# A change to a kernel

A Trainium2 kernel in Tile. Each change is traced through the code before it is run; then its result is given, and at the end why.

## The inputs

From the reference program:

~~~python
D_MODEL = 1024
BATCH = 1
SEQ = 2048
DEPTH = 1
D_MIX = D_MODEL
GLA_WIDTH = D_MIX // 2
GLA_HEADS = 4
GLA_DK = GLA_WIDTH // 2 // GLA_HEADS
GLA_DV = GLA_WIDTH // GLA_HEADS
GLA_RANK = 16
GLA_TAU = 16.0
GLA_CHUNK = 64
DSA_WIDTH = D_MIX - GLA_WIDTH
DSA_HEADS = 8
DSA_DH = DSA_WIDTH // DSA_HEADS
DSA_PATTERN = ((128, 1), (512, 4), (2048, 16))
DSA_BLOCK = 128
REL_BUCKETS = 32
REL_MAX_DIST = 2048
D_FF = 4 * D_MODEL
EPS = 1e-6
NEG = -1e30
IN_SPLITS = (
    GLA_HEADS * GLA_DK,
    GLA_HEADS * GLA_DK,
    GLA_WIDTH,
    GLA_WIDTH,
    GLA_RANK,
    DSA_WIDTH,
    DSA_WIDTH,
    DSA_WIDTH,
)
D_IN = sum(IN_SPLITS)
kernel_name = "hymba_gla_dilated_swa_block"
_drawn_inputs = setup_inputs
def setup_inputs(seed: int = 0) -> dict:
    key = jax.random.key(seed)
    ks = jax.random.split(key, 16)
    f32 = jnp.float32
    nrm = lambda k, shape, scale: jax.random.normal(k, shape, f32) * scale
    return {
        "x": jax.random.normal(ks[0], (BATCH, SEQ, D_MODEL), f32),
        "attn_norm_g": 1.0 + nrm(ks[1], (DEPTH, D_MODEL), 0.02),
        "w_in": nrm(ks[2], (DEPTH, D_MODEL, D_IN), D_MODEL ** -0.5),
        "gla_gate_w2": nrm(ks[3], (DEPTH, GLA_RANK, GLA_HEADS * GLA_DK), GLA_RANK ** -0.5),
        "gla_gate_b": nrm(ks[4], (DEPTH, GLA_HEADS * GLA_DK), 0.1),
        "gla_norm_g": 1.0 + nrm(ks[5], (DEPTH, GLA_WIDTH), 0.02),
        "rel_bias": nrm(ks[6], (REL_BUCKETS, DSA_HEADS), 0.1),
        "w_out": nrm(ks[7], (DEPTH, D_MIX, D_MODEL), D_MIX ** -0.5),
        "mlp_norm_g": 1.0 + nrm(ks[8], (DEPTH, D_MODEL), 0.02),
        "w_ff1": nrm(ks[9], (DEPTH, D_MODEL, D_FF), D_MODEL ** -0.5),
        "w_ff2": nrm(ks[10], (DEPTH, D_FF, D_MODEL), D_FF ** -0.5),
        "final_norm_g": 1.0 + nrm(ks[11], (D_MODEL,), 0.02),
    }
def setup_inputs(seed=0):
    import zlib
    import numpy as np
    out = dict(_drawn_inputs(seed))
    spreads = {}
    factors = {'attn_norm_g': 2.97,
     'gla_gate_b': 3.05,
     'gla_norm_g': 6.558,
     'rel_bias': 6.869,
     'mlp_norm_g': 10.689,
     'final_norm_g': 7.989}
    for name, (base, spread) in spreads.items():
        noise = np.random.default_rng([zlib.crc32(name.encode()), seed]).standard_normal(out[name].shape)
        drawn = base * np.exp(spread * noise) if base else spread * noise
        out[name] = __import__('jax').numpy.asarray(drawn.astype(out[name].dtype))
    for name, factor in factors.items():
        out[name] = (out[name] * factor).astype(out[name].dtype)
    return out
~~~

## The kernel

This version passes the check below. Parts that the changes do not touch are left out, as marked.

~~~python
import math
from contextlib import ExitStack
import numpy as np
import concourse.bass as bass
import concourse.tile as tile
from concourse import mybir
from concourse.masks import make_identity
F32 = mybir.dt.float32
FR = mybir.dt.float32r
I32 = mybir.dt.int32
AF = mybir.ActivationFunctionType
OP = mybir.AluOpType
AX = mybir.AxisListType
S = 2048
D = 1024
NT = S // 128
HT = NT // 2
CH = D // 128
FF = 4096
EPS = 1e-6
BIG = 3e38
NEG = 1e30
GQ, GK, GV, GR, DQ, DK, DV = 0, 256, 512, 1024, 1552, 2064, 2576
DIL = (1, 4, 16)
SLOT = 2112
AHEAD, LAG = 3, 2
OTHER = [7, 9, 10, 11, 12, 13] + [14 * k + n for k in (1, 2, 3) for n in (0, 8, 10, 11, 12, 13)]
G0, GE = 8, 56
BANKS = {"a": 2, "c": 3, "d": 2, "o": 1}
SUMS = """14 = a00 + a02
# ... lines 31 to 57 left out
SUMS = [line.split() for line in SUMS.splitlines()]
EARLY, LATE = 5, 12
SINGLE = {0: "a10", 1: "a13", 2: "a32", 22: "a01"}
PRODUCTS = """1 . =00 +01 | +11
# ... lines 62 to 86 left out
def _product(line):
    left, right = line.split("|")
    sign, chained, *parts = left.split()
    read = lambda w: (w[0], int(w[1]), int(w[2]))
    return float(sign), chained == "c", [read(w) for w in parts], [read(w) for w in right.split()]
PRODUCTS = [_product(line) for line in PRODUCTS.splitlines()]
NPH = len(PRODUCTS)
RESIDUAL = {(0, 1): 5, (3, 0): 6, (0, 0): 7, (1, 0): 8, (3, 1): 9, (2, 1): 10, (1, 1): 11, (2, 0): 14}
MADE = [int(w[0]) for w in SUMS if w[0][0] != "t"]
AT = {p: i for i, p in enumerate(MADE + list(SINGLE))}
def emit(tc, a, stop=99):
    nc = tc.nc
    V, A, G, T, SP = nc.vector, nc.scalar, nc.gpsimd, nc.tensor, nc.sync
    es = ExitStack()
    const = es.enter_context(tc.tile_pool(name="const", bufs=1))
    up = es.enter_context(tc.tile_pool(name="up", bufs=1))
    psum = es.enter_context(tc.tile_pool(name="psum", bufs=1, space=bass.MemoryType.PSUM))
    dram = es.enter_context(tc.tile_pool(name="dram", bufs=1, space=bass.MemoryType.DRAM))
    def ps(tag):
        return psum.tile([128, 512], F32, name="ps_" + tag, tag=tag, bufs=BANKS[tag])
    def slot(name, dt=F32, n=SLOT):
        return up.tile([128, SLOT], dt, name=name, tag="u", bufs=25)[:, :n]
    def view(t, shape):
        n = int(np.prod(shape))
        names = "abcd"[:len(shape)]
        return t[:, :n].rearrange(f"p ({' '.join(names)}) -> p {' '.join(names)}", **dict(zip(names, shape)))
    def bcast_row(ap, n):
        return bass.AP(tensor=ap.tensor, offset=ap.offset, ap=[[0, 128], [1, n]])
    def mm3(out, sh, sl, mh, ml, first, last, **kw):
        T.matmul(out, sh, mh, start=first, stop=False, **kw)
        T.matmul(out, sl, mh, start=False, stop=False, **kw)
        T.matmul(out, sh, ml, start=False, stop=last, **kw)
    def token_rows(ap, c, row, width=D):
        return bass.AP(tensor=ap.tensor, offset=ap.offset + c * 128 * row,
                       ap=[[row, 16], [16 * row, 8], [1, width]])
    A.preload_act_table_set("natural_log_exp_and_others")
    ident = const.tile([128, 128], F32, name="ident")
    make_identity(nc, ident)
    perm = const.tile([128, 128], F32, name="perm")
# ... lines 126 to 128 left out
    pair = const.tile([128, 2], F32, name="pair")
# ... lines 130 to 132 left out
    stats = const.tile([128, 48], F32, name="stats")
    gn = stats[:, 44:]
    stat_at = [0]
    def stat(n=1):
        if stat_at[0] + n > 44:
            stat_at[0] = 0
        s = stats[:, stat_at[0]:stat_at[0] + n]
        stat_at[0] += n
        return s
    def rstd_of(ssq, width, n=1, bias=eps):
        r = stat(n)
        A.activation(r, ssq, AF.Ln, bias=bias, scale=1.0 / width)
        A.activation(r, r, AF.Exp, scale=-0.5)
        return r
    def normed(src, dst, g):
        ss = stat()
        A.activation(dst, src, AF.Square, accum_out=ss)
        r = rstd_of(ss, D)
        V.scalar_tensor_tensor(dst, src, r, g, op0=OP.mult, op1=OP.mult)
    def split_transposed(src, dst, tags="cd"):
        for q in range(2):
            pv = view(ps(tags[q]), (4, 128))
            for k in range(4):
                T.transpose(pv[:, k, :], src[:, (4 * q + k) * 128:(4 * q + k + 1) * 128], ident)
            oh, ol = dst(q)
            A.activation(oh, pv, AF.Copy)
            V.tensor_tensor(ol, pv, oh.bitcast(F32), op=OP.subtract)
    def T_slots(name, n):
        return [[[view(slot(f"{name}{b}{q}{i}", FR), (4, 512)) for i in range(2)] for q in range(2)] for b in range(n)]
    def T_of(m, t):
        return lambda q: [m[t // 4][q][i][:, :, t % 4 * 128:t % 4 * 128 + 128] for i in range(2)]
    def T_at(m, c, b, cols=slice(0, 512)):
        return [m[b][c // 4][i][:, c % 4, cols] for i in range(2)]
    def log_sigmoid(e, p):
        A.activation(e, p, AF.Abs)
        A.activation(e, e, AF.Exp, scale=-1.0)
        A.activation(e, e, AF.Ln, bias=1.0)
        V.scalar_tensor_tensor(e, p, 0.0, e, op0=OP.min, op1=OP.subtract)
    gqD = dram.tile([2, 128, S], F32, name="gqD")
    gkD = dram.tile([2, 128, S], F32, name="gkD")
    gvD = dram.tile([S, 512], F32, name="gvD")
    srD = dram.tile([S, 512], F32, name="srD")
    glD = dram.tile([S, 256], F32, name="glD")
    qD = [dram.tile([128, 2, S], F32, name=f"qD{p}") for p in range(4)]
    kD = [dram.tile([128, 2, S], F32, name=f"kD{p}") for p in range(4)]
    vD = dram.tile([S, 512], F32, name="vD")
    vN = dram.tile([S, 512], F32, name="vN")
    boD = [[dram.tile([S, 132], F32, name=f"boD{p}_{b}") for b in range(2)] for p in range(4)]
    mixD = dram.tile([S, D], F32, name="mixD")
    hD = dram.tile([S, D], F32, name="hD")
    hTD = dram.tile([2, 7, 128, 4, 512], F32, name="hTD")
    actD = dram.tile([NPH, 128, 8, 2, 256], F32, name="actD")
    rowD = dram.tile([8, 3, 384], F32, name="rowD")
    rbD = [dram.tile([8, 128, 384], F32, name=f"rbD{d}") for d in range(3)]
    x2 = a["x"].rearrange("o s d -> (o s) d")
    misc = slot("misc", FR)
    gB = misc[:, :D].bitcast(F32)
    w2b, w2raw = misc[:, D + 512:D + 768], misc[:50, D + 768:D + 1024]
    gTs = [misc[:, D + 768 + 128 * i:D + 896 + 128 * i] for i in range(2)]
    small = const.tile([128, 96], F32, name="small")
    lows = [misc[:, 2 * D:2 * D + 50], small[:, :50].bitcast(FR)]
    GP = 1056
    xp, bp, acc = slot("xp"), slot("bp"), [slot("acc") for _ in range(3)]
# ... lines 196 to 198 left out
    def stage():
        stg_at[0] = (stg_at[0] + 1) % 4
        return stg_ring[:, stg_at[0]]
    groups = [("dv", DV, 256), ("gr", GR, 264), ("dq", DQ, 128), ("dk", DK, 128), ("dq", DQ + 256, 128),
              ("dk", DK + 256, 128), ("gq", GQ, 128), ("gk", GK, 128), ("gv", GV, 256)]
    NG = len(groups)
    scales = {"dq": -0.125, "gq": 0.125}
    order, linked = (1, 2, 5, 6, 3, 7, 4), (1, 2, 6, 5, 7, 3, 4)
    chained = lambda g: groups[g % NG][2] == 128
    jobs = [(g, j) for g in range(2 * NG) for j in (linked if chained(g) else order)]
    swapped = [False, False]
    for g in range(2, 2 * NG):
# ... lines 211 to 213 left out
    raws = [view(t, (2, 4, 264)) for t in raw_slots]
    combs = [slot("wcomb", FR) for _ in range(3)]
    TF = {j: [slot(f"tb{j}", FR) for _ in range(2 if j < 7 else 1)] for j in order}
    xt = slot("xt")
    TF[7].append(slot("wcomb", FR))
    TB = {j: [view(t, (4, 512)) for t in TF[j]] for j in order}
    xs = [t[:, D * q:D * q + D] for t in (xp, bp) for q in range(2)] + [c22[:, :D], last[:, :D]]
    xs += [xt[:, D * q:D * q + D] for q in range(2)]
    gD, wD = dram.tile([1, D], F32, name="gD"), dram.tile([17, 256], F32, name="wD")
    nTD = dram.tile([7, 128, 4, 512], F32, name="nTD")
    def raw_of(g, n):
        w = groups[g % NG][2]
        if w > 128:
            return raws[n][:, :, :, :w]
        return view(raw_slots[n][:, GP * (g % NG % 2):], (2, 4, 128))
    def load_w(g, n, k):
        if g < 2 * NG:
            _, c0, w = groups[g % NG]
            (SP if g < 2 or chained(g) else G).dma_start(raw_of(g, n)[:, k], w_in[:, 4 * k:4 * k + 4, c0 + n * w:c0 + n * w + w])
    def comb(at, w):
        t = view(combs[at % 3], (2, 4, max(w, 256)))
        return [t[:, q, :, :w] for q in range(2)]
# ... lines 236 to 239 left out
        kind, _, w = groups[g % NG]
# ... lines 241 to 268 left out
    FREE = {}
    for g in range(2 * NG):
        if not chained(g):
            FREE[g] = {5: [(0, 0)], 3: [(0, 1)], 4: [(1, 1)], 7: [(1, 0)]}
            if chained(g + 1):
# ... lines 274 to 276 left out
        else:
            FREE[g] = {1: [(0, 0)], 2: [(1, 0)], 3: [(0, 1)], 4: [(1, 1)]}
        for j in order:
            FREE[g].setdefault(j, [])
    def gate(glow, t):
        gT, l = gTs[t % 2], lows[t % 2]
        hi = bass.AP(tensor=l.tensor, offset=l.offset, ap=[*l.ap[:1], [33, 2], [1, 16]])
        A.activation(hi, glow[:, None, :].to_broadcast([128, 2, 16]), AF.Copy)
        V.tensor_tensor(l[:, 17:33], glow, l[:, 0:16].bitcast(F32), op=OP.subtract)
        pt = ps("d")
        T.transpose(pt[:50, :128], l.bitcast(F32), ident)
        V.tensor_copy(gT[:50], pt[:50, :128])
        gated.append(t)
    def gate_product(t):
        gT = gTs[t % 2]
        pg = ps("d")[:, :256]
        T.matmul(pg, gT, w2b, start=True, stop=True)
        e = stage()[:, :256]
        log_sigmoid(e, pg)
        SP.dma_start(glD[t * 128:t * 128 + 128], e)
    def outputs(g):
        if g == 0:
            return c11, c12, c21, CX
        return (c11, c22, c21, c12) if swapped[g] else (c11, c12, c21, c22)
    by_rows = lambda v: v.rearrange("p (c i r) -> p c r i", c=4, i=8)
    def finish(g, n, k, i, q=None):
# ... lines 303 to 305 left out
        if w == 128:
# ... lines 307 to 310 left out
            pr = (c0 - (DQ if kind == "dq" else DK)) // 128 + n
            lo, hi = c[:, :512], c[:, 512:1024].bitcast(FR)
            if q is None:
                q = lo
# ... lines 315 to 338 left out
    banks, held, behind, gated = [0], {}, [], []
    def bank():
        banks[0] += 1
        return ps("acao"[banks[0] % 4])
    first_w = [[combs[1], TF[7][1]], [combs[0], combs[2]]]
    def prep_block(n, k):
        w = view(first_w[n][k], (2, 4, 256))
        split(w[:, 0], w[:, 1], raws[n][:, k, :, :256])
    def block(n, k, t):
        i, e = t % 4, t % 2
        if k == e == 0:
            held["first", n, t] = bank()
        q = held["first", n, t - e][:, 256 * e:256 * e + 256]
        B = TB[((1, 2), (4, 3))[t // 4][k]]
        W = view(first_w[n][k], (2, 4, 256))
        tk = slice(i * 128, i * 128 + 128)
        for c in range(4):
            mm3(q, B[0][:, c, tk], B[1][:, c, tk], W[:, 0, c], W[:, 1, c], k == c == 0, k == 1 and c == 3)
    def taken(n, t):
        i = t % 4
        A.activation(outputs(0)[2 * n + t // 4][:, 256 * i:256 * i + 512], held["first", n, t], AF.Copy)
        for m in (i, i + 1):
            finish(0, n, t // 4, m)
    def product(at, i):
        g, j = jobs[at]
        kind, _, w = groups[g % NG]
# ... lines 365 to 370 left out
        B, W = TB[j], comb(at, w)
# ... lines 372 to 393 left out
            def done(*which, q=None):
                for t in range(i - e, i + 1):
                    for n, k in which:
                        finish(g, n, k, t, q)
# ... lines 398 to 448 left out
    def spread_bias(d, h):
        row = rowD[h:, d]
        tc.keep_in_program_order(
            SP.dma_start(rbD[d][h:h + 2].rearrange("h p n -> p h n"),
                         bass.AP(tensor=row.tensor, offset=row.offset, ap=[[0, 128], [3 * 384, 2], [1, 384]])))
    def split(hi, lo, src):
        A.activation(hi, src, AF.Copy)
        V.tensor_tensor(lo, src, hi.bitcast(F32), op=OP.subtract)
    def x_load(t, dst):
        SP.dma_start(dst, x2[t * 128:t * 128 + 128])
    X = {}
    def x_stat(t):
        ss = stat()
        A.activation(c12[:, :D], xs[t], AF.Square, accum_out=ss)
        r, X[t] = stat(), stat()
        V.tensor_scalar(r, ss, 1.0 / D, EPS, op0=OP.mult, op1=OP.add)
        G.tensor_tensor(X[t], r, mhalf, op=OP.pow)
    def x_scale(t, cs=slice(0, D)):
        V.scalar_tensor_tensor(xs[t][:, cs], xs[t][:, cs], X[t], CX[:, cs], op0=OP.mult, op1=OP.mult)
    def transposed(xt, last=None, pin=False, by=ident):
        out = []
        for q in range(2):
            pv = view(ps("cd"[q]), (4, 128))
            for k in range(4):
                of = xt[:, (4 * q + k) * 128:(4 * q + k + 1) * 128]
                ins = T.transpose(pv[:, k, :], last if last is not None and 4 * q + k == 7 else of, by)
                if pin and q + k == 0:
                    tc.keep_in_program_order(ins)
            out.append(pv)
        return out
    def parts(j, i):
        return [v[:, :, i * 128:i * 128 + 128] for v in TB[j]]
    def kept(t, pv):
        for q in range(2):
            A.activation(view(xs[t][:, 512 * q:], (4, 128)), pv[q], AF.Copy)
    def first_half(t, pv):
        i = t % 4
        if t < 4:
            split(*parts(1, i), pv[0])
            split(*parts(2, i), pv[1])
            return
        t1, t2 = [view(xs[t][:, 512 * q:], (4, 128)) for q in range(2)]
        split(*parts(4, i), pv[0])
        split(*parts(3, i), pv[1])
        V.tensor_tensor(t1, pv[0], view(xs[i], (4, 128)), op=OP.subtract)
        V.tensor_tensor(t2, pv[1], t1, op=OP.subtract)
    def sum_parts(i):
        for q in range(2):
            split(*parts(5 + q, i), view(xs[i + 4][:, 512 * q:], (4, 128)))
    def sixth_sum(i):
        b21, t2 = [view(xs[k][:, 512:], (4, 128)) for k in (i, i + 4)]
        V.tensor_tensor(b21, b21, t2, op=OP.subtract)
    def last_sums(i):
        b11, t2 = view(xs[i], (4, 128)), view(xs[i + 4][:, 512:], (4, 128))
        V.tensor_tensor(b11, t2, b11, op=OP.subtract)
# ... lines 504 to 531 left out
    def pin(ins, h):
        if h == 0:
            tc.keep_in_program_order(ins)
    def load_head(h):
        pr, hh = divmod(h, 2)
        t = pairs[h] = [slot("qs", FR, S)]
        pin(SP.dma_start(t[0].bitcast(F32), qD[pr][64 * hh:64 * hh + 64].rearrange("r d s -> (r d) s")), h)
        yield
        for part in range(2):
            t.append(slot(f"k{part + 1}", FR, S))
            rows = kD[pr][64 * hh:64 * hh + 64, part]
            pin(SP.dma_start(t[-1].bitcast(F32), bass.AP(tensor=rows.tensor, offset=rows.offset,
                                                         ap=[[2 * S, 64], [0, 2], [1, S]])), h)
            yield
    def reload(n):
        j, cs = order[n // 2], slice(1024 * (n % 2), 1024 * (n % 2) + 1024)
        t = (xp, bp)[n // 2 % 2][:, cs]
        SP.dma_start(t, nTD[j - 1].rearrange("p c s -> p (c s)")[:, cs])
        def rest():
            hi, lo = [v[:, cs] for v in TF[j]]
            tc.keep_in_program_order(A.activation(hi, t, AF.Copy))
            V.tensor_tensor(lo, t, hi.bitcast(F32), op=OP.subtract)
            if n + 4 < 14:
                back.append(reload(n + 4))
        return rest
# ... lines 557 to 581 left out
        def turned(t):
            return transposed(xs[t], by=perm)
        def both(n, t):
            for k in range(2):
                block(n, k, t)
# ... lines 587 to 686 left out
    wsD = {j: dram.tile([2, 128, 2, 2, 512], F32, name=f"wsD{j}") for j in (1, 12)}
    def split_wo():
        raw, pieces = view(slot("wsum"), (2, D)), view(slot("wsplit", FR), (2, 2, 512))
        for c in range(2):
            G.dma_start(raw[:, c], wo[:, c])
# ... lines 692 to 705 left out
    for at in range(7, len(jobs)):
        g = jobs[at][0]
        prep(at + 2)
        if at in (7 * NG - 7, 7 * NG - 6):
            back.extend(reload(2 * (at - 7 * NG + 7) + k) for k in range(2))
        for i in range(4 if groups[g % NG][2] > 128 else 1):
            ready = gated[:]
# ... lines 713 to 722 left out
        if at in OTHER:
# ... lines 724 to 731 left out
        if at in (len(jobs) - 13, len(jobs) - 10, len(jobs) - 9):
            next(heads)
        if at in (7 * NG + 3, 7 * NG + 5):
# ... lines 735 to 773 left out
    def pack_q(h, br, part):
        if part == 0:
            packed[h, br] = slot("qp", FR, S)
        src, dst = pairs[h][0], packed[h, br]
        if br == 1:
            dst = dst[:, 512 * part:512 * part + 512].rearrange("e (r i) -> e i r", r=4)
            src = src[:, 512 * part:512 * part + 512].rearrange("e (i r) -> e i r", r=4)
        else:
            dst = dst.rearrange("e (r i) -> e r i", r=16)[:, 4 * part:4 * part + 4]
            src = src.rearrange("e (i r) -> e r i", r=16)[:, 4 * part:4 * part + 4]
        G.tensor_copy(dst, src)
    def windows(br, n):
        step = (1, 4, 1)[br]
        if br == 2:
            return n, [0]
        return (n, [0]) if n < step else (n - step, [0, 1])
    def k_cols(t, br, first, n):
        if br == 0:
            return t[:, 128 * first:128 * first + 128 * n]
        if br == 1:
            b, r = divmod(first, 4)
            return t.rearrange("p (x r i) -> p r x i", r=4, i=8)[:, r, 16 * b:16 * b + 16 * n, :]
        return t.rearrange("p (x r i) -> p r x i", r=16, i=8)[:, first]
    turn = [0]
    ring = {}
    def work(name):
        i = ring.get(name, 0)
        ring[name] = (i + 1) % 4
        return ring[name + "s"][:, i]
    class Unit:
        def __init__(self, b, ns):
            self.b, self.ns = b, ns
            self.blocks = []
        def scores(self):
# ... lines 808 to 810 left out
            O = self.b.O
# ... lines 812 to 850 left out
        def values(self):
            hh = self.b.h % 2
            cols = slice(hh * 65, hh * 65 + 65)
            for i, (_, n, blk, first, last) in enumerate(self.blocks):
                if n % 4 == 0 and first:
                    self.b.opsum = view(ps("a"), (4, 65))
                T.matmul(self.b.opsum[:, n % 4], self.pt[:, i * 128:i * 128 + 128], self.b.v[:, blk, cols],
                         start=first, stop=last)
                if n % 4 == 3 and last:
                    V.tensor_copy(self.b.O[:, n - 3:n + 1, cols], self.b.opsum)
                yield
    class Branch:
        pass
    def store_branch(pr, br, O, half=1):
        dst = boD[pr][br - 1]
        if br == 1:
            bs = slice(2 * half, 2 * half + 2)
            issue_later(2 - half, dst.rearrange("(b p r) n -> p b (r n)", b=4, r=4)[:, bs],
                        O.rearrange("p (b r) n -> p b (r n)", b=4)[:, bs])
        else:
            issue_later(3, dst.rearrange("(p r) n -> p (r n)", r=16), O.rearrange("p r n -> p (r n)"))
    def combine_load(pr, half):
        ts, u = slice(8 * half, 8 * half + 8), slot("cmb")
        R = [view(u[:, 1056 * b:], (8, 132)) for b in range(2)]
        for b in range(2):
            SP.dma_start(R[b], boD[pr][b].rearrange("(t p) n -> p t n", p=128)[:, ts])
        return R
    def combine(pr, t0, n, loaded, X):
        ts = slice(t0, t0 + n)
        R = [outs[pr, 0][:, ts], *[r[:, t0 % 8:t0 % 8 + n] for r in loaded]]
        at = (small if t0 < 8 else gst["small"])[:, t0 // 4 % 2 * 48 if n == 4 else 0:]
        E, Z, M = view(at, (3, n, 2)), view(at[:, 6 * n:], (2, n, 2)), view(at[:, 10 * n:], (n, 2))
        nm = [r[:, :, 130:132] for r in R]
        den = [r[:, :, 0:130:129] for r in R]
        W = X if pr == 3 else G
# ... lines 886 to 915 left out
    def issue_later(n, *args):
        due.append((clock[0] + n, args))
    def issue(now):
        clock[0] = now
        for x in [x for x in due if x[0] <= now]:
            due.remove(x)
            SP.dma_start(*x[1])
# ... lines 923 to 949 left out
    def gla_load(t):
        if t < NT:
            tk = slice(t * 128, t * 128 + 128)
            SP.dma_start(gst["g"][t % 2], glD[tk])
            SP.dma_start(gst["gq"], gqD.rearrange("j p s -> p j s")[:, :, tk])
            SP.dma_start(gst["gk"], gkD.rearrange("j p s -> p j s")[:, :, tk])
    def gla_load_v(t):
        if t < NT:
            tk = slice(t * 128, t * 128 + 128)
            SP.dma_start(gst["gv"][t % 2], gvD[tk])
            SP.dma_start(gst["sr"][t % 2], srD[tk])
# ... lines 961 to 973 left out
    def gla_scores(t):
        em, pa = gst["em"][t % 2], view(ps("o"), (4, 128))
        for j in range(2):
            T.matmul(pa[:, 2 * j:2 * j + 2], em[:, j], gst["eq"][t % 2][:, j], start=True, stop=True)
        V.copy_predicated(gst["AT"], gst["cm"][:, None, :].to_broadcast([128, 4, 128]), pa)
# ... lines 979 to 1035 left out
    WO, WB = {}, {}
    def block_view(j, c):
        if (j, c // 2) not in WB:
            WB[j, c // 2] = view(slot(f"wb{j}", FR), (2, 2, 512))
        return [WB[j, c // 2][:, c % 2, i] for i in range(2)]
    def load_parts(j, h):
        t = slot(f"wb{j}", FR, 2048)
        WB[j, h] = view(t, (2, 2, 512))
        SP.dma_start(t.bitcast(F32), wsD[j][h].rearrange("p c i n -> p (c i n)"))
    def wo_part(j, c):
        if j in (2, 3):
            return [WO[c][:, i, 512 * (j - 2):512 * (j - 2) + 512] for i in range(2)]
        return block_view(j, c)
    def load_wo(c):
        if isinstance(c, tuple):
            load_parts(*c)
        else:
            raw = slot("woraw")[:, :D]
            SP.dma_start(raw, wo[:, c])
            w = WO[c - 4] = view(slot("wo", FR), (2, D))
            split(w[:, 0], w[:, 1], raw)
    wtD = dram.tile([4, 128, 2 * D], F32, name="wtD")
# ... lines 1058 to 1071 left out
    def mix_wo(c):
        raw = slot("wtraw")
        for k in range(2):
            SP.dma_start(raw[:, D * k:D * k + D], wtD[c, :, D * k:D * k + D])
        for k, j in ((1, 5), (3, 6), (2, 4), (0, 7)):
            split(*block_view(j, c), raw[:, 512 * k:512 * k + 512])
# ... lines 1078 to 1087 left out
    def alternate(*streams):
        streams = list(streams)
        while streams:
            for x in list(streams):
                if next(x, streams) is streams:
                    streams.remove(x)
    def before(b):
        pr, hh = divmod(b.h, 2)
        if (pr, b.br) not in outs:
            outs[pr, b.br] = view(slot(f"O{b.br}"), (NT, 132))
        b.head, b.O = pairs[b.h], outs[pr, b.br]
    def after(b):
        pr, hh = divmod(b.h, 2)
        if hh and b.br:
            store_branch(pr, b.br, b.O)
        if hh and pr < 3:
            vs[pr + 1, b.br] = load_v(pr + 1, b.br, lambda n, *f: at_unit(clock[0] + AHEAD + 1 + 2 * n, *f))
    units = []
    plan = {}
    def at_unit(n, *f):
        plan.setdefault(n, []).append(f)
    got, running = {}, {}
    def combine_at(pr, t0, n, at, steps):
        if at is not None:
            at_unit(at + AHEAD, lambda: got.update({(pr, t0 // 8): combine_load(pr, t0 // 8)}))
        def step():
            if (pr, t0) not in running:
                running[pr, t0] = combine(pr, t0, n, got[pr, t0 // 8], V if pr == 3 and t0 % 8 else G)
            next(running[pr, t0], None)
        for k in steps:
            at_unit(k + AHEAD, step)
    for pr in range(4):
# ... lines 1120 to 1122 left out
        for hh, br in seq:
# ... lines 1124 to 1140 left out
            elif hh:
                for n in range(0, NT, 4):
                    for w in (was, b):
                        units.extend(Unit(w, range(n + k, n + k + 2)) for k in (0, 2))
                for n, at in ((0, 8), (4, 15), (8, 14), (12, 18)):
                    combine_at(3, n, 4, first + 5 + n // 8 if n % 8 == 0 else None, [first + at + k for k in range(4)])
            was = b
    NU = len(units)
# ... lines 1149 to 1179 left out
    for _ in gla:
# ... lines 1181 to 1190 left out
    hb4 = [view(bb[:, 512 * q:], (4, 128)) for q in range(4)]
    rb, TF, TB = [], {}, {}
    norms = []
    def store_T(t, *which):
        half, i = t // HT, t % 4
        for j, q in which:
            SP.dma_start(hTD[half, j - 1][:, :, i * 128:i * 128 + 128], hb4[q] if isinstance(q, int) else q)
    def norm_row(h, t):
        ss = stat()
        A.activation(scr, h, AF.Square, accum_out=ss)
        r = rstd_of(ss, D)
        V.scalar_tensor_tensor(h, h, r, gM, op0=OP.mult, op1=OP.mult)
        k = t % HT // 4
        for q in range(2):
            pv = view(ps("c"), (4, 128))
            for c in range(4):
                T.transpose(pv[:, c], h[:, (4 * q + c) * 128:(4 * q + c + 1) * 128], ident)
            A.activation(hb4[2 * k + q], pv, AF.Copy)
        store_T(t, *(((1, 0), (2, 1)) if k == 0 else ((3, 3),)))
    def norm_sums(t, x):
        b11, b21, b12, b22 = hb4
        t2, t4, t3 = [view(v, (4, 128)) for v in (x[:, 0, :512], x[:, 0, 512:], x[:, 1, :512])]
        V.tensor_tensor(b12, b12, b11, op=OP.subtract)
        V.tensor_tensor(t2, b22, b12, op=OP.subtract)
        V.tensor_tensor(t4, b21, t2, op=OP.subtract)
        V.tensor_tensor(t3, t2, b11, op=OP.subtract)
        store_T(t, (5, b12), (6, t2), (4, t4), (7, t3))
    turns = [0]
    def token_pieces(half, first, pace):
        parts_at = {}
        for n in range(14):
            parts_at.setdefault(first + n * pace // 100, []).append(n)
        piece = lambda n: rb[n // 2 % 2][:, 1024 * (n % 2):1024 * (n % 2) + 1024]
        def load(n):
            if n < 14:
                SP.dma_start(piece(n), hTD[half, order[n // 2] - 1][:, 2 * (n % 2):2 * (n % 2) + 2].rearrange("p c s -> p (c s)"))
        def step(at):
            if at == first - 4:
                while len(rb) < 2:
                    rb.append(slot("rb"))
                for n in range(4):
                    load(n)
            for n in parts_at.get(at, ()):
                j = order[n // 2]
                if j not in TF:
                    TF[j] = [slot(f"hb{j}", FR) for _ in range(2)]
                    TB[j] = [view(v, (4, 512)) for v in TF[j]]
                cs = slice(1024 * (n % 2), 1024 * (n % 2) + 1024)
                split(*[v[:, cs] for v in TF[j]], piece(n))
                load(n + 4)
        return step
    tiles = [8 * half + i + 4 * k for half in range(2) for i in range(4) for k in range(2)]
    mxs, xhs = {}, {}
    def load_mix(p):
        if p < 8:
            u = mxs[p] = view(slot("mx"), (2, D))
            for e in range(2):
                t = tiles[2 * p + e]
                to = D - 128 if t < 8 else D
                for cs in (slice(0, 512), slice(512, to)) if p == 0 else (slice(0, to),):
                    SP.dma_start(u[:, e, cs], mixD[t * 128:t * 128 + 128, cs])
    def load_x(p, pin=False):
        if p < 8:
            u = xhs[p] = view(slot("xh"), (2, D))
            for e in range(2):
                t = tiles[2 * p + e]
                ins = SP.dma_start(u[:, e], x2[t * 128:t * 128 + 128])
                if pin:
                    tc.keep_in_program_order(ins)
    def mix_block(p, e, q, tag):
        t = tiles[2 * p + e]
        pv = view(ps(tag), (4, 128))
        for k in range(4):
            of = mxs[p][:, e, (4 * q + k) * 128:(4 * q + k + 1) * 128]
            T.transpose(pv[:, k], outs[3, 0][:, t, 1:129] if t < 8 and 4 * q + k == 7 else of, ident)
        return pv
    w1 = a["w_ff1"].rearrange("o (c p) n -> p (o c) n", p=128)
    NP = FF // 256
    order = (1, 2, 6, 5, 7, 3, 4)
    apart = [(g, j) for g in range(2) for j in order]
    mixed = [(0, 1), (0, 2), (0, 6), (1, 1), (0, 5), (1, 2), (0, 7), (1, 6), (0, 3), (1, 5), (0, 4), (1, 7), (1, 3), (1, 4)]
    jobs1 = [(g + n, j) for g in range(0, 2 * NP, 2) for n, j in (mixed if g in (0, NP - 2, NP) else apart)]
    raw1, combs1, acc1 = [], [], []
    def load_w1(g, halves=(0, 1)):
        if g < 2 * NP:
            if len(raw1) < 2:
                raw1.append(view(slot("w1raw"), (CH, 256)))
            g0 = g % NP * 256
            for k in halves:
                G.dma_start(raw1[g % 2][:, 4 * k:4 * k + 4], w1[:, 4 * k:4 * k + 4, g0:g0 + 256])
    def prep1(at):
        if at >= len(jobs1):
            return
        g, j = jobs1[at]
        if not combs1:
            combs1.extend(view(c[:, 1024 * q:], (2, 4, 128)) for c in [slot("w1comb", FR) for _ in range(2)]
                          for q in range(2))
        r = raw1[g % 2]
        (a11, a12), (a21, a22) = [[r[:, 4 * k:4 * k + 4, n * 128:n * 128 + 128] for k in range(2)] for n in range(2)]
        c = combs1[at % 4]
        split(c[:, 0], c[:, 1], {1: a11, 2: a12, 6: a11, 5: a21, 7: a11, 3: a12, 4: a22}[j])
        if j == 2:
            V.tensor_tensor(a21, a21, a22, op=OP.add)
            V.tensor_tensor(a11, a21, a11, op=OP.subtract)
            V.tensor_tensor(a12, a12, a11, op=OP.subtract)
        if j == 6:
            V.tensor_tensor(a11, a22, a11, op=OP.subtract)
        if j in (7, 4):
            load_w1(g + 2, (0,) if j == 7 else (1,))
    tags = list("acdcadco")
    def bank():
        tags.append(tags.pop(0))
        return ps(tags[-1])
    xs1, ring1, even, odd, sums1, banks = [], [], [], [], [], {}
    def act_block(name, cs):
        i, k = int(name[1]), int(name[2])
        t, lo = divmod(i, 2)
        return cs[k % 2][:, 2 * (k // 2) + t, 256 * lo:256 * lo + 256]
    def act_sums(half, q, cs, which):
        if not ring1:
            ring1.extend([view(slot("ring1"), (8, 256)), view(xs1[0][:, 1024:], (4, 256))])
        outs_, temps = ring1
        for name, _, x, op, y in which:
            at = MADE.index(int(name)) if name[0] != "t" else None
            value = lambda v: (act_block(v, cs) if v[0] == "a" else temps[:, int(v[1])] if v[0] == "t"
                               else outs_[:, MADE.index(int(v)) % 8])
            dst = temps[:, int(name[1])] if at is None else outs_[:, at % 8]
            V.tensor_tensor(dst, value(x), value(y), op=OP.add if op == "+" else OP.subtract)
            if at is not None and at % 2:
                SP.dma_start(actD[at - 1:at + 1, :, q, half].rearrange("r p s -> p r s"), outs_[:, at % 8 - 1:at % 8 + 1])
            yield
    def product1(at):
        g, j = jobs1[at]
        half, gh = divmod(g, NP)
        q, par = divmod(gh, 2)
        if not xs1:
            xs1.append(slot("xs1"))
        cs = even if par == 0 else odd
        if len(cs) < (2, 1)[par]:
            cs.append(view(slot("acc1"), (4, 512)))
        C4 = cs[q % len(cs)]
        X = xs1[0][:, 512 * par:512 * par + 512]
        c11, c12, c21, c22 = [C4[:, n] for n in range(4)]
        both = (even[q % len(even)], C4)
        if j in (1, 2, 5):
            banks[par, j] = bank()
        p = banks[par, {6: 1, 7: 1, 4: 1, 3: 5}.get(j, j)]
        B, W = TB[j], combs1[at % 4]
        for c in range(4):
            mm3(p, W[:, 0, c], W[:, 1, c], B[0][:, c], B[1][:, c], c == 0 and j in (1, 2, 5), c == 3,
                skip_group_check=True)
        def square(v):
            A.activation(v, v, AF.Relu)
            A.activation(v, v, AF.Square)
        def single(n):
            for r, name in SINGLE.items():
                if int(name[2]) % 2 == par and 2 * (int(name[2]) // 2) + int(name[1]) // 2 == n:
                    SP.dma_start(actD[AT[r], :, q, half], act_block(name, both))
        if j in (1, 6, 5):
            A.activation(c22 if j == 5 else X, p, AF.Copy)
        elif j == 2:
            V.tensor_tensor(c11, p, X, op=OP.add)
            square(c11)
            single(0)
        elif j == 7:
            V.tensor_tensor(c22, p, c22, op=OP.add)
            square(c22)
            single(3)
        elif j == 3:
            V.tensor_tensor(c12, p, X, op=OP.add)
            square(c12)
            single(1)
            if par:
                sums1.append(act_sums(half, q, both, SUMS[EARLY:LATE]))
        else:
            A.activation(c21, p, AF.Relu)
            A.activation(c21, c21, AF.Square)
            single(2)
            sums1.append(act_sums(half, q, both, SUMS[LATE:] if par else SUMS[:EARLY]))
    def some_sums(n=3):
        for _ in range(n):
            while sums1 and next(sums1[0], 0) == 0:
                sums1.pop(0)
    order = (1, 2, 6, 5, 7, 3, 4)
    combs0, raw0, held0 = [], [], {}
    def raw_block(p, e, q):
        if p < 8:
            if not raw0:
                raw0.append(view(slot("ar"), (4, 4, 128)))
            A.activation(raw0[0][:, 2 * e + q], mix_block(p, e, q, "c"), AF.Copy)
    def prep0(g):
        if g >= 56:
            return
        if not combs0:
            combs0.extend(view(c[:, 1024 * q:], (2, 4, 128)) for c in [slot("mcomb", FR) for _ in range(3)]
                          for q in range(2))
        a11, a12, a21, a22 = [raw0[0][:, n] for n in range(4)]
        j, c = order[g % 7], combs0[g % 6]
        split(c[:, 0], c[:, 1], {1: a11, 2: a12, 6: a11, 5: a21, 7: a11, 3: a12, 4: a22}[j])
        if j == 2:
            V.tensor_tensor(a21, a21, a22, op=OP.add)
            V.tensor_tensor(a11, a21, a11, op=OP.subtract)
            V.tensor_tensor(a12, a12, a11, op=OP.subtract)
        if j == 6:
            V.tensor_tensor(a11, a22, a11, op=OP.subtract)
    def row_done(p, e):
        t = tiles[2 * p + e]
        SP.dma_start(hD[t * 128:t * 128 + 128], xhs[p][:, e])
        norms.append((norm_row, xhs[p][:, e], t))
        if e:
            norms.append((norm_sums, t, xhs[p]))
    def next_norm():
        if norms:
            f, *args = norms.pop(0)
            f(*args)
    def product0(g):
        p, j = g // 7, order[g % 7]
        if j in (1, 2, 5):
            held0[j] = ps({1: "a", 2: "o", 5: "d"}[j])
        b = held0[{6: 1, 7: 1, 4: 1, 3: 5}.get(j, j)]
        c = combs0[g % 6]
        for k in range(4):
            mm3(b, c[:, 0, k], c[:, 1, k], *wo_part(j, k), k == 0 and j in (1, 2, 5), k == 3, skip_group_check=True)
        e, n = {1: (0, 0), 2: (0, 0), 6: (0, 1), 3: (0, 1), 5: (1, 1), 7: (1, 1), 4: (1, 0)}[j]
        x = xhs[p][:, e, 512 * n:512 * n + 512]
        V.tensor_tensor(x, b, x, op=OP.add)
        if j in (3, 4):
            row_done(p, j == 4)
    def plain_rows(p, e):
        m = view(slot("mT", FR), (2, CH, 128))
        for q in range(2):
            split(*[m[:, i, 4 * q:4 * q + 4] for i in range(2)], mix_block(p, e, q, "c"))
        return m
    load_mix(0)
    nxt = plain_rows(0, 0)
    for at in range(4):
        p, e = divmod(at, 2)
        m = nxt
        if at == 0:
            load_x(0, True)
            tc.keep_in_program_order(SP.dma_start(gM, bcast_row(a["mlp_norm_g"], D)))
        if at in (0, 2):
            nxt = plain_rows(p, 1)
            load_mix(p + 1)
            load_x(p + 1)
        if at == 1:
            nxt = plain_rows(1, 0)
        mix_wo(at)
        if at == 3:
            for n in range(4):
                raw_block(2, n % 2, n // 2)
            load_mix(3)
            for g in range(14, 16):
                prep0(g)
        b = [ps("ad"[e]), ps("ad"[e])]
        parts_ = 2 if at < 2 else 1
        for q in range(parts_):
            for n in range(2):
                for c in range(q * CH // parts_, (q + 1) * CH // parts_):
                    mm3(b[n], m[:, 0, c], m[:, 1, c], *wo_part(((1, 12), (2, 3))[c // 4][n], c % 4), c == 0, c == CH - 1)
                if q == parts_ - 1:
                    x = xhs[p][:, e, 512 * n:512 * n + 512]
                    V.tensor_tensor(x, b[n], x, op=OP.add)
        next_norm()
        row_done(p, e)
        if at == 3:
            prep0(16)
    half0, half1 = token_pieces(0, -6, 110), token_pieces(1, 7 * (NP - 2) + 3, 130)
    for g in range(14, 56):
        p, i = divmod(g, 7)
        prep0(g + 3)
        product0(g)
        if i in (0, 1, 5):
            next_norm()
        if i == 2:
            load_x(p + 1)
            raw_block(p + 1, 0, 0)
            raw_block(p + 1, 1, 0)
        if i == 3:
            raw_block(p + 1, 0, 1)
        if i == 4:
            raw_block(p + 1, 1, 1)
            load_mix(p + 2)
        half0(g - 56)
        if g in (49, 54):
            load_w1(int(g > 49))
        if g >= 54:
            prep1(g - 54)
    w2 = a["w_ff2"].rearrange("o (c p) n -> p (o c) n", p=128)
    out2 = a["out"].rearrange("o s d -> (o s) d")
    raw_a, comb_a, raw_b, comb_b, state, fin = [], [], [], [], [], {}
    LAST = 4 * NPH
    def load_a(n, by=SP):
        if n < 2 * NPH:
            p, k = divmod(n, 2)
            if len(raw_a) < 2:
                raw_a.append(view(slot("ra"), (4, 512)))
            by.dma_start(raw_a[n % 2], actD[AT[p], :, 4 * k:4 * k + 4].rearrange("p q h s -> p q (h s)"))
    def prep_a(n):
        if n >= LAST:
            return
        if len(comb_a) < 3:
            comb_a.append(view(slot("ca", FR), (2, 2, 512)))
        c, r = comb_a[n % 3], raw_a[n // 2 % 2][:, n % 2 * 2:n % 2 * 2 + 2]
        if PRODUCTS[n // 4][0] > 0:
            split(c[:, 0], c[:, 1], r)
        else:
            A.activation(c[:, 0], r, AF.Copy, scale=-1.0)
            V.scalar_tensor_tensor(c[:, 1], r, -1.0, c[:, 0].bitcast(F32), op0=OP.mult, op1=OP.subtract)
        if n % 2:
            wanted.append(n // 2 + 2)
    fetched, wanted = {}, []
    def w2_part(n, k, m):
        first = 8 * (n % 4) + 2 * (k % 2) + k // 2
        return w2[:, first:first + 5:4, 512 * m:512 * m + 512]
    def state_of(n):
        if len(state) < 2:
            state.extend(view(slot("bs"), (4, 512)) for _ in range(2))
        return state[n % 4 // 2][:, n % 2 * 2:n % 2 * 2 + 2]
    def fetch_b(n):
        if n >= LAST:
            return
        if not raw_b:
            raw_b.extend(view(v[:, 1024 * e:], (2, 512)) for v in [slot("rb2") for _ in range(2)] for e in range(2))
        fetched[n] = []
        for op, k, m in PRODUCTS[n // 4][2]:
            if op != "=":
                v = raw_b[turns[0] % 4]
                turns[0] += 1
                SP.dma_start(v, w2_part(n, k, m))
                fetched[n].append((op, v))
    def update_b(n, engines=None):
        if n >= LAST:
            return
        v = state_of(n)
        for op, k, m in PRODUCTS[n // 4][2]:
            if op == "=":
                SP.dma_start(v, w2_part(n, k, m))
        sums = fetched.pop(n)
        for e, (op, r) in enumerate(sums):
            (engines or ((G,), (V, V))[len(sums) - 1])[e].tensor_tensor(v, v, r, op=OP.add if op == "+" else OP.subtract)
    def prep_b(n):
        if n >= LAST:
            return
        if len(comb_b) < 3:
            comb_b.append(view(slot("cb", FR), (2, 2, 512)))
        v = comb_b[n % 3]
        split(v[:, 0], v[:, 1], state_of(n))
    def output(C, row, i, last=False):
        scr = fin["scr"][:, 512 * (i % 2):512 * (i % 2) + 512]
        ss, part = stat(2), stat()
        for n in range(2):
            A.activation(scr, C[n], AF.Square, accum_out=ss[:, n:n + 1])
            if n == 0:
                if last:
                    G.tensor_tensor(C[0], C[0], fin["g"][:, :512], op=OP.mult)
                A.activation(part, ss[:, 0:1], AF.Copy, bias=EPS, scale=1.0 / D)
        r = rstd_of(ss[:, 1:2], D, bias=part)
        V.scalar_tensor_tensor(C[1], C[1], r, fin["g"][:, 512:], op0=OP.mult, op1=OP.mult)
        if last:
            A.activation(C[0], C[0], AF.Copy, scale=r)
        else:
            V.scalar_tensor_tensor(C[0], C[0], r, fin["g"][:, :512], op0=OP.mult, op1=OP.mult)
        SP.dma_start(out2[row:row + 128, 512:], C[1])
# ... lines 1555 to 1557 left out
    for n, (_, _, _, targets) in enumerate(PRODUCTS):
        for _, k, m in targets:
            done_at[k] = n
    began = {}
    for n, (_, _, _, targets) in enumerate(PRODUCTS):
        for _, k, m in targets:
            began.setdefault((k, m), n)
    def begin(ph):
        if "g" not in fin and ph >= 2:
            v = slot("gf")
            fin["g"], fin["scr"] = v[:, :D], v[:, D:2 * D]
            SP.dma_start(fin["g"], bcast_row(a["final_norm_g"], D))
        for (k, m), n in RESIDUAL.items():
            if n == ph:
                for h in range(2):
                    G.dma_start(acc2[k, m][:, 2 * h:2 * h + 2],
                                h6[k // 2, k % 2, :, h, :, 512 * m:512 * m + 512], accum_op=OP.add)
# ... lines 1575 to 1588 left out
    def mm2(p, n, c, i, first):
        l, r = comb_a[n % 3], comb_b[n % 3]
        tk = slice(i * 128, i * 128 + 128)
        mm3(p, l[:, 0, c, tk], l[:, 1, c, tk], r[:, 0, c], r[:, 1, c], first and n % 4 == 0 and c == 0,
            n % 4 == 3 and c == 1, skip_group_check=True)
    for at in range(len(jobs1)):
# ... lines 1595 to 1597 left out
        if at in (1, 2, 4):
# ... lines 1599 to 1616 left out
    for ph, (_, chained, _, _) in enumerate(PRODUCTS):
        if not chained:
            held2[ph % 2] = [ps(t) for t in ("acdc", "adco")[ph % 2]]
        P = held2[ph % 2]
        for k in range(4):
# ... lines 1622 to 1624 left out
            update_b(n + 4)
            if n + 6 not in fetched:
                fetch_b(n + 6)
            prep_a(n + 2)
# ... lines 1629 to 1633 left out
            if ph < NPH - 1 or k < 2:
                for c in range(2):
                    for i in range(4):
                        mm2(P[i], n, c, i, not chained)
        left = P
    for i in range(4):
# ... lines 1640 to 1644 left out
def _order():
    r, i = np.divmod(np.arange(128), 8)
    return 16 * i + r
def _buckets(dist):
    n = np.maximum(dist, 0)
    large = 16 + (np.log(np.maximum(n, 1) / 16) / math.log(2048 / 16) * 16).astype(np.int32)
    return np.where(n < 16, n, np.minimum(large, 31)).astype(np.int32)
# ... lines 1652 to 1665 left out
_INS = ["x", "attn_norm_g", "w_in", "gla_gate_w2", "gla_gate_b", "gla_norm_g", "rel_bias", "w_out",
        "mlp_norm_g", "w_ff1", "w_ff2", "final_norm_g"]
def build(nc, inputs, stop=99):
    arrays, aps = {}, {}
    for name in _INS:
        arrays[name] = np.ascontiguousarray(inputs[name])
    arrays.update(_constants())
    for name, v in arrays.items():
        aps[name] = nc.dram_tensor(name, v.shape, mybir.dt.from_np(v.dtype), kind="ExternalInput").ap()
    aps["out"] = nc.dram_tensor("out", (1, S, D), F32, kind="ExternalOutput").ap()
    with tile.TileContext(nc, schedule_with_timeline_sim=True) as tc:
        emit(tc, aps, stop)
    return arrays
def kernel(**inputs):
    import concourse.bacc as bacc
    from concourse.bass_utils import run_bass_kernel_spmd
    nc = bacc.Bacc("TRN2", target_bir_lowering=False, num_devices=1)
    arrays = build(nc, inputs)
    r = run_bass_kernel_spmd(nc, [arrays], core_ids=[0])
    return r.results[0]["out"]
~~~

## The check

Each version is built for the chip and then run in the instruction-level simulator with its race detector on. The run must end, and the outputs must be finite and agree with the reference within bounds. A version can fail by a data race, a semaphore race, a deadlock, NaN or inf, wrong values, a read of memory that it has not written, or a refusal by the build. The simulator fills memory that was never written with NaN and refuses most reads of bytes that still belong to an earlier tile. Tile gives a tile its slot at its first write; tiles of one tag take their slots in the order in which the code first writes them, while other ready work may be reordered; a deadlock over slots is found when the kernel is built. The race detector takes semaphore waits and drains, with what follows from them, as order. Queue order serves between TensorE's matmuls and transposes, except in the row-tile case below; on another engine it does not order a compute instruction's write after an earlier compute instruction's read, whatever the distance. It also counts as data races, when nothing orders them, two engines on one PSUM bank and 32-partition quadrant, reads included; two matmuls from different row tiles of one tiling mode into one bank and quadrant; and two Pool instructions in which different Q7 cores both read or both write the same 16 partitions, the cores being counted from each operand's start partition. A wait on an engine's compute instruction covers its earlier compute instructions. Most reads of SBUF or PSUM bytes last written under another tensor's name are refused, padding included.

## Change 1, to the kernel above

~~~diff
--- before.py
+++ after.py
@@ -1270,7 +1270,7 @@
     apart = [(g, j) for g in range(2) for j in order]
     mixed = [(0, 1), (0, 2), (0, 6), (1, 1), (0, 5), (1, 2), (0, 7), (1, 6), (0, 3), (1, 5), (0, 4), (1, 7), (1, 3), (1, 4)]
     jobs1 = [(g + n, j) for g in range(0, 2 * NP, 2) for n, j in (mixed if g in (0, NP - 2, NP) else apart)]
-    raw1, combs1, acc1 = [], [], []
+    raw1, acc1 = [], []
     def load_w1(g, halves=(0, 1)):
         if g < 2 * NP:
             if len(raw1) < 2:
@@ -1282,12 +1282,9 @@
         if at >= len(jobs1):
             return
         g, j = jobs1[at]
-        if not combs1:
-            combs1.extend(view(c[:, 1024 * q:], (2, 4, 128)) for c in [slot("w1comb", FR) for _ in range(2)]
-                          for q in range(2))
         r = raw1[g % 2]
         (a11, a12), (a21, a22) = [[r[:, 4 * k:4 * k + 4, n * 128:n * 128 + 128] for k in range(2)] for n in range(2)]
-        c = combs1[at % 4]
+        c = combs0[at % 4]
         split(c[:, 0], c[:, 1], {1: a11, 2: a12, 6: a11, 5: a21, 7: a11, 3: a12, 4: a22}[j])
         if j == 2:
             V.tensor_tensor(a21, a21, a22, op=OP.add)
@@ -1335,7 +1332,7 @@
         if j in (1, 2, 5):
             banks[par, j] = bank()
         p = banks[par, {6: 1, 7: 1, 4: 1, 3: 5}.get(j, j)]
-        B, W = TB[j], combs1[at % 4]
+        B, W = TB[j], combs0[at % 4]
         for c in range(4):
             mm3(p, W[:, 0, c], W[:, 1, c], B[0][:, c], B[1][:, c], c == 0 and j in (1, 2, 5), c == 3,
                 skip_group_check=True)
@@ -1382,10 +1379,10 @@
         if g >= 56:
             return
         if not combs0:
-            combs0.extend(view(c[:, 1024 * q:], (2, 4, 128)) for c in [slot("mcomb", FR) for _ in range(3)]
+            combs0.extend(view(c[:, 1024 * q:], (2, 4, 128)) for c in [slot("mcomb", FR) for _ in range(2)]
                           for q in range(2))
         a11, a12, a21, a22 = [raw0[0][:, n] for n in range(4)]
-        j, c = order[g % 7], combs0[g % 6]
+        j, c = order[g % 7], combs0[g % 4]
         split(c[:, 0], c[:, 1], {1: a11, 2: a12, 6: a11, 5: a21, 7: a11, 3: a12, 4: a22}[j])
         if j == 2:
             V.tensor_tensor(a21, a21, a22, op=OP.add)
@@ -1408,7 +1405,7 @@
         if j in (1, 2, 5):
             held0[j] = ps({1: "a", 2: "o", 5: "d"}[j])
         b = held0[{6: 1, 7: 1, 4: 1, 3: 5}.get(j, j)]
-        c = combs0[g % 6]
+        c = combs0[g % 4]
         for k in range(4):
             mm3(b, c[:, 0, k], c[:, 1, k], *wo_part(j, k), k == 0 and j in (1, 2, 5), k == 3, skip_group_check=True)
         e, n = {1: (0, 0), 2: (0, 0), 6: (0, 1), 3: (0, 1), 5: (1, 1), 7: (1, 1), 4: (1, 0)}[j]
@@ -1472,7 +1469,7 @@
             raw_block(p + 1, 1, 1)
             load_mix(p + 2)
         half0(g - 56)
-        if g in (49, 54):
+        if g in (49, 53):
             load_w1(int(g > 49))
         if g >= 54:
             prep1(g - 54)
~~~

### Trace

1. The diff, hunk by hunk.
- `combs1` leaves the list initialisation; `raw1, acc1` stay.
- `prep1`: the creation of two `w1comb` slots (tag "u") goes; its target becomes `combs0[at % 4]`.
- `product1`: the stationary operand `W` becomes `combs0[at % 4]`.
- `prep0`: `mcomb` goes from three "u" slots to two, so six views become four; the index becomes `g % 4`.
- `product0`: the index becomes `g % 4`.
- Phase-0 loop: `load_w1(1)` moves from g=54 to g=53, which moves the first write of the second `w1raw` slot.

2. Names and scope. `combs0` is assigned in `emit` after `prep1` and `product1` are defined. They read it as a closure, and the first call, `prep1(0)`, comes at g=54, after `combs0, raw0, held0 = [], [], {}` and after the list is filled by `prep0(14)`. Every printed use of `combs1` is replaced. Lines 1595 to 1597 and 1599 to 1616 are left out, so nothing is claimed about a use there.

3. Shapes. Old `combs1` and new `combs0` views are both `view(c[:, 1024 * q:], (2, 4, 128))` on FR slots of 2112 columns: q=1 covers columns 1024 to 2047. Two slots times two q gives indices 0 to 3, and `% 4` stays within them. `W[:, 0, c]` is [128,128] stationary and `B[0][:, c]` is 512 columns moving, one 2 KiB bank, as before. `split` is still A plus V writing SBUF. The operands are legal.

4. Can the shorter ring overwrite a live matrix in phase 0? The first trips:
- at=3 issues `prep0(14)`→2, `prep0(15)`→3, then `prep0(16)`→0.
- g=14: `prep0(17)`→1, `product0(14)` reads 2.
- g=15: `prep0(18)`→2, whose old content 14 was read by `product0(14)`, already issued; then `product0(15)` reads 3.
- Middle trip, g=30: `prep0(33)`→1, whose old content 29 was read at g=29; `product0(30)` reads 2.
- g=52: `prep0(55)`→3, old content 51 read at g=51; `product0(52)` reads 0.
- g=53 to 55: `prep0` returns through `if g >= 56`; the products read 1, 2, 3.

Each write follows in program order the read of what it replaces. Tile turns that into a semaphore wait of A and V on TensorE, so the values are right.

5. Does that wait make a cycle? `prep0(g+3)` waits for `product0(g-1)`, which needs `prep0(g-1)`, its bank and `wo_part`, all traced earlier. The bank's release rests on V adds of earlier products. Every edge points backwards in the code. The lead is three matrices with a ring of four, so one spare entry remains.

6. The hand-over to phase 1, where the same views change users.
- g=54: `product0(54)` reads 2, then `prep1(0)` writes 0, last read by `product0(52)`.
- g=55: `product0(55)` reads 3, then `prep1(1)` writes 1, last read by `product0(53)`.
- The next unwritten job is 2, targeting entry 2, content 54, and then job 3 on entry 3, content 55; both reads are traced before the jobs1 loop begins.

The call that preps later jobs sits in the left-out lines; since only `prep1(0)` and `prep1(1)` precede the loop, and the ring length for these jobs was already 4, the modulus meets the same distances as before. All of job `at`'s 1024 elements are written by the split (`c[:, 0]`, `c[:, 1]`) before `product1` reads them, under the same tile's name. No stale or NaN bytes result.

7. Slot pressure from the combs. Before, phase 0 held three `mcomb` and phase 1 two `w1comb`, with both sets asked for around g=54. Now two are held throughout both phases. The first phase holds one fewer, the second the same number. Extending the life of `mcomb` therefore adds nothing over the old set at any point. Tag order loses three first writes and gains none.

8. Slot pressure from the moved load. Does `w1raw` at g=53 demand a slot that is only freed later? It now comes ahead of `half0(-2)`, which creates hb6. From `-6 + n*110//100`: n=0 at g=50 makes hb1 (two slots), n=2 at g=52 makes hb2, n=4 at g=54 makes hb6; `rb` takes two at g=46.

What remains live after `product0(53)`: WO 4 (j=3 at g=54), wb4 2, combs 2, rb 2, hb1 2, hb2 2, xh about 2, the first w1raw 1. That is 17. The tiles behind `hb4`, `scr` and `gM` are in left-out lines. wb1, wb6, wb5 and wb7 saw their last reads at g=49, 51, 52 and 53, all before the request; `raw0` was last read by `prep0(55)` at g=52; `mxs[7]` at g=46.

Compare with the passing code at g=52. While hb2 was asked for, wb5 (2), wb7 (2) and raw0 (1) were live or just ending, and three combs were held. Between that request and the new one, wb7 ends, with no "u" request besides. Two slots plus one comb are thus gained, against one taken. The request at g=53 has room by backward releases only.

9. At g=54, hb6 wants two slots with w1raw now held one trip earlier. The set after `product0(54)` is the old one with w1raw counted before instead of after and one comb slot more, and WO ends with that product. The total after g=54 is below the old one, because the old one added two w1comb while one or more mcomb still waited for `product0(55)`.

10. Data of the moved load. `load_w1(1)` writes the fresh `raw1[1]` by two G-issued DMAs; `len(raw1) < 2` holds since g=49 made only the first, and `g % 2 = 1` picks the second. Its first reader is `prep1(3)`, job (1,1) of `mixed`. `load_w1(2)` and later are issued in `prep1` at j=7 and j=4, unchanged. A DMA into a reused slot waits for its old accessors. Neighbours on the Pool queue are DMAs only in the printed part, so no two Pool compute instructions meet over it.

11. PSUM and pinning. No `ps` call, tag or `keep_in_program_order` is moved; banks a, o, d and c keep their sequence. The chip-level bank rule is met as before, since Tile serialises engine pairs on a bank.

12. Weighing. No certain fault was met. The riskiest new access is `prep1(1)` writing entry 1 and the next preps writing entries 2 and 3 while phase-0 products may still be running; it closes on `c = combs0[g % 4]` in `product0`, traced earlier on the same tile, which the write must wait for. A small doubt stays on slot order and on the unseen lines. The forecast is a pass, with slightly less slack on TensorE's feed.

Verdict before the run: it passes the check (chance of passing: 90 in 100).

### Result

The version passed the check. It also gave the right result on a Trainium2 chip.

## Why change 1 passed

A near version deadlocked:

~~~text
DeadlockException: Deadlock detected!
Tile acc1_11359 (needed by I-11707, InstTensorTensor from kernel.py::1349) is waiting for a slot of tag 'u' of pool 'up' (bufs=25); all of that tag's slots are held by acc1_11337, acc1_11440, hb1_11219, hb1_11220, hb2_11258, hb2_11259, hb3_11503, hb3_11504, hb4_11542, hb4_11543, hb5_11352, hb5_11353, hb6_11304, hb6_11305, hb7_11430, hb7_11431, mcomb_10137, mcomb_10138, mcomb_10139, rb_11099, rb_11100, ring1_11602, w1raw_11183, w1raw_11279, xs1_11336.
If the tiles on a line above must be live at the same time, raise bufs= for their tag or give some of them another tag.
  line 1680, in kernel: arrays = build(nc, inputs)
[cut]
~~~

From that version to this one:

~~~diff
--- before.py
+++ after.py
@@ -1285,5 +1285,5 @@
         r = raw1[g % 2]
         (a11, a12), (a21, a22) = [[r[:, 4 * k:4 * k + 4, n * 128:n * 128 + 128] for k in range(2)] for n in range(2)]
-        c = combs0[(at + 56) % 6]
+        c = combs0[at % 4]
         split(c[:, 0], c[:, 1], {1: a11, 2: a12, 6: a11, 5: a21, 7: a11, 3: a12, 4: a22}[j])
         if j == 2:
@@ -1333,5 +1333,5 @@
             banks[par, j] = bank()
         p = banks[par, {6: 1, 7: 1, 4: 1, 3: 5}.get(j, j)]
-        B, W = TB[j], combs0[(at + 56) % 6]
+        B, W = TB[j], combs0[at % 4]
         for c in range(4):
             mm3(p, W[:, 0, c], W[:, 1, c], B[0][:, c], B[1][:, c], c == 0 and j in (1, 2, 5), c == 3,
@@ -1380,8 +1380,8 @@
             return
         if not combs0:
-            combs0.extend(view(c[:, 1024 * q:], (2, 4, 128)) for c in [slot("mcomb", FR) for _ in range(3)]
+            combs0.extend(view(c[:, 1024 * q:], (2, 4, 128)) for c in [slot("mcomb", FR) for _ in range(2)]
                           for q in range(2))
         a11, a12, a21, a22 = [raw0[0][:, n] for n in range(4)]
-        j, c = order[g % 7], combs0[g % 6]
+        j, c = order[g % 7], combs0[g % 4]
         split(c[:, 0], c[:, 1], {1: a11, 2: a12, 6: a11, 5: a21, 7: a11, 3: a12, 4: a22}[j])
         if j == 2:
@@ -1406,5 +1406,5 @@
             held0[j] = ps({1: "a", 2: "o", 5: "d"}[j])
         b = held0[{6: 1, 7: 1, 4: 1, 3: 5}.get(j, j)]
-        c = combs0[g % 6]
+        c = combs0[g % 4]
         for k in range(4):
             mm3(b, c[:, 0, k], c[:, 1, k], *wo_part(j, k), k == 0 and j in (1, 2, 5), k == 3, skip_group_check=True)
~~~

The easiest place to break is the slot count of tag `u` in the feed-forward loop, where `bufs=25`. The near version's message lists 25 holders: 14 `hb`, 3 `mcomb`, 2 `acc1`, 2 `rb`, 2 `w1raw`, 1 `ring1` and 1 `xs1`. `acc1_11359` waits for one more. That total follows from the message. The code adds that `if len(cs) < (2, 1)[par]` makes three `acc1` in all, so the full set with three `mcomb` is 26.

In that version `combs0[(at + 56) % 6]` kept all three matrix slots in use through the loop. Here `for _ in range(2)` with `combs0[at % 4]` keeps two, which equals the two `w1comb` of the passing kernel. The same set, with the third `acc1`, is exactly 25.

Four views also suffice for the data. `prep0(g + 3)` stands before `product0(g)`, so entries g to g+3 are live together, and the overwritten one was last read by `product0(g - 1)`. At the hand-over `prep1(0)` and `prep1(1)` write entries 0 and 1, last read by `product0(52)` and `product0(53)`. Tile orders each such write after the earlier read.

The message gives the waiting instruction's kind and its line, 1349. Counted from `B, W = TB[j]`, line 1335 in the diff above, that line is `V.tensor_tensor(c11, p, X, op=OP.add)`.

The trace in hindsight. Step 7 decided it with "the second the same number", a comparison with the old kernel rather than a count to 25.

Step 5, "one spare entry remains": `prep0(g + 3)` precedes `product0(g)`, so all four are live.

Step 7, "both sets asked for around g=54": `mcomb` is first written by `prep0(14)` at `at == 3`. "Adds nothing over the old set at any point": in code order, between `product0(55)` and `prep1(2)`, the old kernel needs one comb slot and this one two.

Step 9, "added two w1comb": `prep1(0)` and `prep1(1)` both write the first one. The total is then equal (two comb slots each), not "below".

Step 8, "three combs were held" and "plus one comb": with `g % 6` the second `mcomb` tile holds entries 2 and 3 and has its last read in `product0(51)`. When hb2 is asked for at g=52 the old kernel therefore needs two comb slots, as many as this one needs at g=53, and no comb slot is gained.

Step 8's "xh about 2" is a guess, and `hb4`, `scr`, `gM` rest on left-out lines. The pass settles the slot-order doubt; the chip result was right too.

To carry over. When one phase's buffers are kept for the next instead of being released, add up all slots of that tag live at the later phase's peak, including tiles made lazily, and compare with `bufs`; then check that the shorter ring still covers the lead plus the entry in use.
